# A change to a kernel

A Trainium2 kernel in Tile. Each change is traced through the code before it is run; then its result is given, and at the end why.

## The inputs

From the reference program:

~~~python
D_MODEL = 1024
BATCH = 1
SEQ = 1024
DEPTH = 1
GRID_W = 64
N_HEADS_A = 8
HEAD_DIM = 64
W_ATTN = N_HEADS_A * HEAD_DIM
WIN_H = 8
WIN_W = 16
N_BLOCKS_B = 8
BLOCK_W = 64
W_LRU = N_BLOCKS_B * BLOCK_W
CONV_W = 4
C_LRU = 8.0
SPLITS = (W_ATTN, W_ATTN, W_ATTN, W_ATTN, W_LRU, W_LRU, D_MODEL, D_MODEL)
D_IN = sum(SPLITS)
ALPHA = (2 * DEPTH) ** 0.25
BETA = (8 * DEPTH) ** -0.25
LN_EPS = 1e-5
kernel_name = "hybrid_natten_rglru_deepnorm_encoder"
_drawn_inputs = setup_inputs
def setup_inputs(seed: int = 0) -> dict:
    key = jax.random.key(seed)
    ks = jax.random.split(key, 16)
    f32 = jnp.float32
    D = D_MODEL
    x = jax.random.normal(ks[0], (BATCH, SEQ, D), f32)
    emb_ln_g = 1.0 + 0.01 * jax.random.normal(ks[1], (D,), f32)
    emb_ln_b = 0.01 * jax.random.normal(ks[2], (D,), f32)
    w_in = jax.random.normal(ks[3], (DEPTH, D, D_IN), f32) * D ** -0.5
    rpb = 0.1 * jax.random.normal(ks[4], (DEPTH, N_HEADS_A, 2 * WIN_H - 1, 2 * WIN_W - 1), f32)
    conv_w = jax.random.normal(ks[5], (DEPTH, CONV_W, W_LRU), f32) * CONV_W ** -0.5
    conv_b = 0.01 * jax.random.normal(ks[6], (DEPTH, W_LRU), f32)
    lru_gate_w = jax.random.normal(ks[7], (DEPTH, 2, 2, N_BLOCKS_B, BLOCK_W, BLOCK_W), f32) * BLOCK_W ** -0.5
    lru_gate_b = 0.01 * jax.random.normal(ks[8], (DEPTH, 2, 2, N_BLOCKS_B, BLOCK_W), f32)
    a_c = jax.random.uniform(ks[9], (DEPTH, 2, W_LRU), f32, 0.9, 0.999)
    a_base = a_c ** (1.0 / C_LRU)
    lru_lambda = jnp.log(a_base) - jnp.log1p(-a_base)
    w_branch_attn = jax.random.normal(ks[10], (DEPTH, W_ATTN, D), f32) * (W_ATTN ** -0.5) * BETA
    w_branch_lru = jax.random.normal(ks[11], (DEPTH, W_LRU, D), f32) * (W_LRU ** -0.5) * BETA
    b_merge = 0.01 * jax.random.normal(ks[12], (DEPTH, 2, D), f32)
    w_out = jax.random.normal(ks[13], (DEPTH, D, D), f32) * (D ** -0.5) * BETA
    ln_g = 1.0 + 0.01 * jax.random.normal(ks[14], (DEPTH, D), f32)
    ln_b = 0.01 * jax.random.normal(ks[15], (DEPTH, D), f32)
    return {"x": x, "emb_ln_g": emb_ln_g, "emb_ln_b": emb_ln_b, "w_in": w_in, "rpb": rpb,
            "conv_w": conv_w, "conv_b": conv_b, "lru_gate_w": lru_gate_w, "lru_gate_b": lru_gate_b,
            "lru_lambda": lru_lambda, "w_branch_attn": w_branch_attn, "w_branch_lru": w_branch_lru,
            "b_merge": b_merge, "w_out": w_out, "ln_g": ln_g, "ln_b": ln_b}
def setup_inputs(seed=0):
    import zlib
    import numpy as np
    out = dict(_drawn_inputs(seed))
    spreads = {}
    factors = {'emb_ln_g': 5.257,
     'emb_ln_b': 4.091,
     'rpb': 8.0,
     'conv_b': 5.943,
     'lru_gate_b': 64.0,
     'w_branch_attn': 3.997,
     'b_merge': 35.963,
     'ln_g': 33.115,
     'ln_b': 32.956}
    for name, (base, spread) in spreads.items():
        noise = np.random.default_rng([zlib.crc32(name.encode()), seed]).standard_normal(out[name].shape)
        drawn = base * np.exp(spread * noise) if base else spread * noise
        out[name] = __import__('jax').numpy.asarray(drawn.astype(out[name].dtype))
    for name, factor in factors.items():
        out[name] = (out[name] * factor).astype(out[name].dtype)
    return out
~~~

## The kernel

This version passes the check below. Parts that the changes do not touch are left out, as marked.

~~~python
import itertools
import math
from contextlib import ExitStack
import concourse.bass as bass
import concourse.tile as tile
from concourse import mybir
from concourse._compat import with_exitstack
from concourse.masks import make_identity
F32 = mybir.dt.float32
F32R = mybir.dt.float32r
AF = mybir.ActivationFunctionType
ALU = mybir.AluOpType
P = 128
S = 1024
D = 1024
NK = D // P
H = 8
DH = 64
GR, GC = 16, 64
NT = S // P
HALF = 512
ALPHA = 2.0 ** 0.25
EPS = 1e-5
TWICE = 4.0
C_LRU = 8.0
N_PAIR = 17
WARM = 18, 4, 6
CONV_AT = (14, 31, 52, 73)
GATE_AT = (21, 31, 42, 52, 63, 73, 84, 94)
LATE_AT = (109, 109, 110, 111, 112)
HEAD_AT = 116
LO_POOL = ("a11", "a22")
HI_POOL = ("a12", "s2", "s1", "s3", "s4")
U_PAIRS = (1, 6)
BLOCKS = (1, 0, 6, 2, 3, 4, 5, 7)
SCORES = (0, 1, 2, 5, 6, 7, 3, 4)
PV_LAG = 3
FILL = (16, 20, 20, 20, 20, 20, 20, 20, 12)
BIAS_W = 7 * P
SM_CW, SM_CB, SM_GB, SM_LAM, SM_BM, SM_N = 0, 16, 20, 36, 44, 60
HALVES = ((slice(0, 64), slice(64, P)), (slice(64, P), slice(0, 64)))
TILES = [(slice(0, GR), slice(8 * i, 8 * i + 8)) for i in range(NT)]
def near(t):
    return range(max(t - 1, 0), min(t + 2, NT))
def tiled(ap, n):
    return ap[:, n * HALF:(n + 1) * HALF].rearrange("p (j r c) -> p j r c", r=GR, c=8)
def gridded(ap, n):
    return ap.rearrange("p (r j c) -> p j r c", r=GR, c=8)[:, 4 * n:4 * n + 4]
@with_exitstack
def encoder_kernel(ctx, tc, x, gb1, gb, w_qk, w_v, w_s, w_ba, w_bb, w_gate, smalls, bias, w_out, out):
    nc = tc.nc
    V, A, G, PE, SP = nc.vector, nc.scalar, nc.gpsimd, nc.tensor, nc.sync
    def pool(name, side="left", **kw):
        return tc.alloc_tile_pool(name=name, bufs=1, side=side, reuse_waits="tile", **kw)
    ps0 = tc.alloc_tile_pool(name="ps0", bufs=4, space=bass.MemoryType.PSUM, reuse_waits="tile")
    psg = tc.alloc_tile_pool(name="psg", bufs=1, space=bass.MemoryType.PSUM, reuse_waits="tile")
    banks = [ps0]
    dram = tc.alloc_tile_pool(name="dram", bufs=1, space=bass.MemoryType.DRAM)
# ... lines 59 to 65 left out
    def bank(name):
        if turns:
            return banks[0].tile([P, HALF], F32, tag=next(turns[0]), bufs=2, name=name)
        if banks[0] is ps0:
            return ps0.tile([P, HALF], F32, tag=f"b{next(places)}", bufs=1, name=name)
        return banks[0].tile([P, HALF], F32, tag="bank", name=name)
    h_d = dram.tile([NT, P, D], F32, name="h_d")
    v_d = dram.tile([4, P, NT, 4 * DH], F32, name="v_d")
    q_d = dram.tile([H // 2, P, 2, S], F32, name="q_d")
    k_d = dram.tile([H // 2, P, 2, S], F32, name="k_d")
    rs_d = dram.tile([H, NT, P], F32, name="rs_d")
    za_d = dram.tile([4, P, S], F32, name="za_d")
    zb_d = dram.tile([4, P, S], F32, name="zb_d")
    yb_d = dram.tile([4, P, S], F32, name="yb_d")
    ga_d = dram.tile([NK, P, S], F32, name="ga_d")
    gb_d = dram.tile([NK, P, S], F32, name="gb_d")
    ident = cst.tile([P, P], F32, name="ident")
    make_identity(nc, ident[:])
    eps_t = cst.tile([P, 1], F32, name="eps_t")
    V.memset(eps_t[:], EPS)
    eps_z = cst.tile([P, 1], F32, name="eps_z")
    V.memset(eps_z[:], EPS * TWICE * TWICE)
    smh = cst.tile([P, SM_N], F32, name="smh")
    warm = cst.tile([P, 1], F32, name="warm")
    A.activation(warm[:], eps_t[:], AF.Sqrt)
    sm = cst.tile([P, SM_N], F32, name="sm")
    def pair(pl, shape, name, **kw):
        return [pl.tile(shape, F32R, name=f"{name}_{c}", **({**kw, "tag": kw["tag"] + c} if "tag" in kw else kw))
                for c in "hl"]
    B11 = pair(hb, [P, 4, HALF], "b11")
    B21 = pair(hb, [P, 4, HALF], "b21")
    B22 = pair(hb, [P, 4, HALF], "b22")
    B12 = pair(hb12, [P, 4, HALF], "b12")
    blocks = [[B11, B12], [B21, B22]]
    def lo_of(eng, lo, full, hi):
        eng.tensor_tensor(lo, full, hi.bitcast(F32), ALU.subtract)
    def mm3(o, ops, quantum=None, first=True, last=True):
        prods = [p for (lh, ll), (rh, rl) in ops for p in ((lh, rh), (ll, rh), (lh, rl))]
        for i, (a, b) in enumerate(prods):
            PE.matmul(o, a, b, start=first and i == 0, stop=last and i == len(prods) - 1,
                      skip_group_check=not (first and last))
            if quantum and i % quantum == quantum - 1:
                yield
    def run(gen):
        for _ in gen:
            pass
    OPS = ("a11", "a12", "s2", "s1", "s3", "s4", "a22")
    INTO = dict(s2="a11", s3="a11", a22="a11", s4="s1")
# ... lines 114 to 118 left out
    wv = [[wsp.tile([P, HALF], F32R, tag=t, bufs=2 if t == "a22" else 1, name=f"wv{c}{k}")
           for k, t in enumerate(v_tags[8 * c:8 * c + 8])] for c in range(2)]
    gb_t = [[wsp.tile([P, HALF], F32, tag=f"s{2 * z + c + 1}", name=f"gb{z}{c}") for c in range(2)] for z in range(2)]
    wvs = [hts[0].tile([P, 4, HALF], F32, tag="ht4" + c, name=f"wvs{c}") for c in "hl"]
    gb_row = hts[2].tile([16, P], F32, tag="ht1h", name="gb_row")
    gb_col = hts[2].tile([P, 16], F32, tag="ht1l", name="gb_col")
    zero = wsp.tile([P, P], mybir.dt.bfloat16, tag="a21", name="zero")
# ... lines 126 to 128 left out
    def qk_load(m):
        qk_s[m] = wpl.tile([P, NK, P], F32, tag="ws", bufs=1, name=f"wqk{m}_s")
        SP.dma_start(qk_s[m][:], w_qk[m])
    def qk_hi(m):
        qk_w[m] = pair(wpl, [P, NK, P], f"wqk{m}", tag="w", bufs=2)
        A.copy(qk_w[m][0][:], qk_s[m][:])
    def qk_lo(m):
        hi, lo = qk_w[m]
        lo_of(G, lo[:], qk_s.pop(m)[:], hi[:])
    def qk_prep(m):
        qk_hi(m)
        qk_lo(m)
    xs, sts = {}, {}
    def load_x(i):
        xs[i] = ln.tile([P, D], F32, tag="x", bufs=5, name=f"x{i}")
        if i < 2:
            for sl in halves:
                SP.dma_start(xs[i][:, sl], x[i][:, sl])
        else:
            SP.dma_start(xs[i][:], x[i])
    def load_wv(c):
        for part in ((0,), (1,)) if c == 0 else ((0, 1),):
            k = 2 * (c % 2) + part[0]
            SP.dma_start(wvs[c // 2][:, k:k + len(part), :], w_v[c][:, part[0]:part[-1] + 1])
    def wv_hi(k):
        A.copy(wv[0][k][:], wvs[k // 4][:, k % 4, :])
    def wv_lo(k):
        lo_of(G, wv[1][k][:], wvs[k // 4][:, k % 4, :], wv[0][k][:])
    def warm_up(n):
        for _ in range(n):
            PE.matmul(clock[:, :P], zero[:], zero[:], start=True, stop=True)
    gps = [[psg.tile([P, HALF], F32, name=f"gps{z}{c}") for c in range(2)] for z in range(2)]
    halves = [slice(c * HALF, (c + 1) * HALF) for c in range(2)]
    def gb_spread(z, c):
        for k in range(4):
            r = 8 * z + 4 * c + k
            PE.transpose(gps[z][c][:, k * P:(k + 1) * P], gb_col[:, r:r + 1].to_broadcast([P, P]), ident[:])
    def gb_copy(z, c):
        A.copy(gb_t[z][c][:], gps[z][c][:])
    def ln_stats(i):
        st, mv, e = (ln.tile([P, n], F32, tag=f"ln{n}{c}", bufs=2, name=f"ln{i}{c}")
                     for n, c in ((12, "t"), (2, "m"), (4, "e")))
        sts[i] = st, mv, e[:, 3:4], e[:, 0:3]
        sd, ve = sts[i][2:]
        for c in range(2):
            V.bn_stats(st[:, 6 * c:6 * c + 6], xs[i][:, halves[c]])
        V.bn_aggr(mv[:], st[:].rearrange("p (c s) -> p c s", c=2))
        V.tensor_scalar(ve[:, 0:1], mv[:, 1:2], EPS, -0.5, ALU.add, ALU.mult)
    def ln_root(i):
        st, mv, sd, ve = sts[i]
        A.activation(sd, mv[:, 1:2], AF.Sqrt, bias=eps_t[:])
    def ln_sums(i):
        ln_stats(i)
        ln_root(i)
    def ln_rstd(i):
        st, mv, sd, ve = sts[i]
        V.reciprocal(sd, sd)
        V.tensor_scalar(ve[:, 1:2], sd, sd, ve[:, 0:1], ALU.mult, ALU.mult)
        V.tensor_scalar(sd, ve[:, 1:2], 1.5, sd, ALU.add, ALU.mult)
    def ln_v(i, c):
        z, (st, mv, sd, ve), sl = xs[i], sts[i], halves[c]
        V.scalar_tensor_tensor(z[:, sl], z[:, sl], mv[:, 0:1], gps[0][c][:], ALU.subtract, ALU.mult)
        if c == 0:
            ln_rstd(i)
        V.scalar_tensor_tensor(z[:, sl], z[:, sl], sd, gps[1][c][:], ALU.mult, ALU.add)
    def ln_scale(i):
        z, (st, mv, sd, ve) = xs[i], sts[i]
        ln_rstd(i)
        V.tensor_scalar(ve[:, 2:3], mv[:, 0:1], -1.0, sd, ALU.mult, ALU.mult)
        A.activation(z[:], z[:], AF.Identity, bias=ve[:, 2:3], scale=sd)
    def ln_g(i):
        z = xs[i]
        for c in range(2):
            for w, op in enumerate((ALU.mult, ALU.add)):
                G.tensor_tensor(z[:, halves[c]], z[:, halves[c]], gb_t[w][c][:], op)
    def keep(i):
        SP.dma_start(h_d[i], xs[i][:])
    tps = {}
    def turn(i, kk):
        tp = tps[i, kk] = bank(f"tp{i}_{kk}")
        for k4 in range(4):
            k = 4 * kk + k4
            PE.transpose(tp[:, k4 * P:(k4 + 1) * P], xs[i][:, k * P:(k + 1) * P], ident[:])
    def ti(i):
        return slice((i % 4) * P, (i % 4 + 1) * P)
    def tp4(i, kk):
        return tps[i, kk][:].rearrange("p (k t) -> p k t", k=4)
    def turn_hi(i, kk):
        A.copy(blocks[kk][i // 4][0][:, :, ti(i)], tp4(i, kk))
    def turn_lo(i, kk):
        hi, lo = blocks[kk][i // 4]
        lo_of(V, lo[:, :, ti(i)], tp4(i, kk), hi[:, :, ti(i)])
    Ts = {}
    tt = {}
    def f(t, i):
        return t[:, :, ti(i)].bitcast(F32)
    def t_full(i):
        tag = ("a22", "a21", "a12", "a22")[i - 4]
        tt[i, 3] = wsp.tile([P, 4, P], F32, tag=tag, bufs=2 if tag == "a22" else 1, name=f"t3_{i}")[:]
        t12 = ln.tile([P, 2, 4, P], F32, tag="x", bufs=5, name=f"t12_{i}")
        tt[i, 1], tt[i, 2] = t12[:, 0], t12[:, 1]
        t1, t2, t3 = (tt[i, c] for c in (1, 2, 3))
        A.copy(t3, tp4(i, 0))
        V.tensor_tensor(t1, tp4(i, 0), f(B11[0], i), ALU.subtract)
        V.tensor_tensor(t1, t1, f(B11[1], i), ALU.subtract)
        V.tensor_tensor(t2, tp4(i, 1), t1, ALU.subtract)
        V.tensor_tensor(t3, tp4(i, 1), t3, ALU.subtract)
    def t_last(i):
        t4 = tt[i, 4] = tt[i, 2]
        V.tensor_tensor(t4, f(B21[0], i), t4, ALU.subtract)
        V.tensor_tensor(t4, t4, f(B21[1], i), ALU.add)
    def t_hi(i, *cs):
        for c in cs:
            A.copy(Ts[c][0][:, :, ti(i)], tt[i, c])
    def t_lo(i, *cs):
        for c in cs:
            lo_of(G, Ts[c][1][:, :, ti(i)], tt[i, c], Ts[c][0][:, :, ti(i)])
    vos, vn = {}, {}
    def v_part(i, kind, ks):
        if i not in vos:
            vos[i], vn[i] = bank(f"v{i}"), 0
        for k in ks:
            a = blocks[k // 4][i // 4][kind == "a"][:, k % 4, ti(i)]
            PE.matmul(vos[i][:], a, wv[kind == "w"][k][:], start=vn[i] == 0, stop=vn[i] == 23)
            vn[i] += 1
    outs = {}
    def v_hi(i):
        vs = outs["v", i] = ln.tile([P, H, 2, DH], F32R, tag="vs", bufs=2, name=f"vs{i}")
        A.copy(vs[:, :, 0, :], vos[i][:].rearrange("p (h d) -> p h d", d=DH))
    def v_lo(i):
        vs = outs["v", i]
        lo_of(V, vs[:, :, 1, :], vos.pop(i)[:].rearrange("p (h d) -> p h d", d=DH), vs[:, :, 0, :])
    def v_store(i):
        SP.dma_start(v_d[:, :, i, :].rearrange("h p c -> p h c"),
                     outs.pop(("v", i))[:].rearrange("p (h e) z d -> p h (e z d)", e=2).bitcast(F32))
    qos = {}
    def q_part(m, n, cols=slice(0, HALF)):
        if (m, n) not in qos:
            qos[m, n] = bank(f"q{m}_{n}")
        run(mm3(qos[m, n][:, cols], [([t[:, 4 * kk + k, :] for t in qk_w[m]], [t[:, k, cols] for t in blocks[kk][n]])
                                     for kk in range(2) for k in range(4)]))
    def q_hi(m, n):
        qs = outs["q", m, n] = ln.tile([P, 2, HALF], F32R, tag="vs", bufs=2, name=f"q{m}{n}")
        A.activation(qs[:, 0, :], qos[m, n][:], AF.Copy, scale=0.125)
    def q_lo(m, n):
        qs = outs["q", m, n]
        V.scalar_tensor_tensor(qs[:, 1, :], qos.pop((m, n))[:], 0.125, qs[:, 0, :].bitcast(F32), ALU.mult, ALU.subtract)
    def q_store(m, n):
        qs = outs.pop(("q", m, n))
        SP.dma_start(q_d[m][:, :, halves[n]], qs[:].bitcast(F32))
    s_a, s_w = {}, {}
    def s_load(p, *names):
        for z, o in enumerate(names if p < N_PAIR else ()):
            if p:
                t = wsp.tile([P, 4, P], F32, tag=o, bufs=2 if o == "a22" else 1, name=f"{o}_{p}f")[:]
            else:
                if z == 0:
                    place = dict(pool=ln, tag="x", bufs=5) if o == "a21" else dict(pool=wpl, tag="ws", bufs=1)
                    both = place.pop("pool").tile([P, 2, 4, P], F32, name=f"{o}_{p}f", **place)
                t = both[:, z]
            SP.dma_start(t, w_s[p, ("a11", "a21", "a12", "a22").index(o)])
            s_a[p, o] = t
    def s_sum(p, *names):
        for o in names if p < N_PAIR else ():
            a, b, op = dict(s1=("a21", "a22", ALU.add), s2=("s1", "a11", ALU.subtract),
                            s3=("a11", "a21", ALU.subtract), s4=("a12", "s2", ALU.subtract))[o]
            t = s_a[p, o] = wsp.tile([P, 4, P], F32, tag=o, name=f"{o}_{p}f")[:]
            V.tensor_tensor(t, s_a[p, a], s_a[p, b], op)
    def s_hi(p, o):
        if p < N_PAIR:
            s_w[p, o] = pair(wsp, [P, 4, P], f"w{o}_{p}", tag="w" + o)
            (G.tensor_copy if p and o in HI_POOL else A.copy)(s_w[p, o][0][:], s_a[p, o])
    def s_lo(p, o):
        if p < N_PAIR:
            hi, lo = s_w[p, o]
            lo_of(G if p and o in LO_POOL else V, lo[:], s_a[p, o], hi[:])
    K0, K1, KS, BOTH = range(4), range(4, 8), range(8), range(2)
    A.dma_start(gb_row[:], gb1.rearrange("o z (r f) -> (o z r) f", f=P))
    load_x(0)
    load_wv(0)
    load_wv(1)
    load_x(1)
    load_wv(2)
    load_wv(3)
    load_x(2)
    qk_load(0)
    load_x(3)
    load_x(4)
    SP.dma_start(sm[:], smalls)
    warm_up(WARM[0])
    PE.transpose(clock[:, 256:272], gb_row[:], ident[:16, :16])
    A.copy(gb_col[:], clock[:, 256:272])
    warm_up(WARM[1])
    for z, c in ((0, 0), (1, 0), (0, 1), (1, 1)):
        gb_spread(z, c)
    warm_up(WARM[2])
    ln_sums(0)
    wv_hi(0)
    wv_hi(1)
    ln_v(0, 0)
    turn(0, 0)
    turn_hi(0, 0)
    warm_up(WARM[2])
    v_part(0, "h", (0,))
    ln_v(0, 1)
    keep(0)
    load_x(5)
    turn(0, 1)
    wv_hi(2)
    wv_hi(3)
    turn_hi(0, 1)
    turn_lo(0, 0)
    wv_hi(4)
    wv_hi(5)
    ln_sums(1)
    turn_lo(0, 1)
    wv_hi(6)
    wv_hi(7)
    for k in KS:
        wv_lo(k)
    v_part(0, "h", (1,))
    v_part(0, "a", (0, 1))
    v_part(0, "h", (2,))
    v_part(0, "a", (2,))
    v_part(0, "w", (0,))
    v_part(0, "h", (3,))
    v_part(0, "a", (3,))
    v_part(0, "w", (1,))
    v_part(0, "h", (4, 5))
    v_part(0, "w", (2,))
    v_part(0, "a", (4, 5))
    for k in (6, 7):
        v_part(0, "h", (k,))
        v_part(0, "a", (k,))
    v_part(0, "w", (3, 4))
    ln_v(1, 0)
    ln_v(1, 1)
    keep(1)
    qk_load(1)
    load_x(6)
    turn(1, 0)
    turn_hi(1, 0)
    qk_prep(0)
    v_part(0, "w", (5,))
    v_part(1, "h", K0)
    turn(1, 1)
    turn_hi(1, 1)
    v_part(0, "w", (6,))
    ln_stats(2)
    turn_lo(1, 0)
    ln_root(2)
    for z in BOTH:
        gb_copy(z, 0)
    v_part(1, "w", K0)
    v_part(0, "w", (7,))
    v_hi(0)
    ln_scale(2)
    for z in BOTH:
        gb_copy(z, 1)
    turn_lo(1, 1)
    ln_g(2)
    v_part(1, "h", K1)
    v_part(1, "a", KS)
    v_part(1, "w", K1)
    ln_sums(3)
    q_part(0, 0, slice(0, 256))
    ln_v(3, 0)
    ln_v(3, 1)
    v_hi(1)
    qk_prep(1)
    psg.release()
    pst = tc.alloc_tile_pool(name="pst0", bufs=4, space=bass.MemoryType.PSUM, reuse_waits="tile")
    for c, pl in zip((4, 3, 1, 2), hts):
        Ts[c] = pair(pl, [P, 4, HALF], f"ht{c}", tag=f"ht{c}")
    T1, T2, T3, T4 = (Ts[c] for c in (1, 2, 3, 4))
    def turned_in(i, kk):
        banks[0] = pst
        turn(i, kk)
        turn_hi(i, kk)
        banks[0] = ps0
    def tile_in(i):
        for kk in BOTH:
            turned_in(i, kk)
    def tile_lo(i):
        for kk in BOTH:
            turn_lo(i, kk)
    def ln_next(i):
        ln_sums(i)
        ln_scale(i)
        ln_g(i)
    keep(2)
    keep(3)
    turned_in(2, 0)
    turned_in(3, 0)
    ln_sums(4)
    v_lo(0)
    v_store(0)
    turned_in(2, 1)
    turned_in(3, 1)
    ln_scale(4)
    ln_g(4)
    tile_lo(2)
    tile_lo(3)
    v_lo(1)
    v_store(1)
    load_x(7)
    ln_next(5)
    for kind in "hwa":
        v_part(2, kind, KS)
    keep(4)
    ln_next(6)
    v_hi(2)
    for kind in "hw":
        v_part(3, kind, KS)
    v_lo(2)
    v_store(2)
    keep(5)
    tile_in(4)
    tile_lo(4)
    ln_next(7)
    v_part(3, "a", KS)
    t_full(4)
    v_hi(3)
    v_lo(3)
    v_store(3)
    keep(6)
    q_part(0, 0, slice(256, HALF))
    tile_in(5)
    q_hi(0, 0)
    t_hi(4, 2, 1, 3)
    t_lo(4, 2, 1, 3)
    tile_lo(5)
    q_lo(0, 0)
    q_store(0, 0)
    keep(7)
    t_full(5)
    q_part(1, 0)
    q_hi(1, 0)
    q_lo(1, 0)
    q_store(1, 0)
    t_hi(5, 2, 1, 3)
    t_lo(5, 2, 1, 3)
    for kind in "hwa":
        v_part(4, kind, KS)
    tile_in(6)
    v_hi(4)
    tile_lo(6)
    v_lo(4)
    v_store(4)
    t_full(6)
    t_hi(6, 2, 1, 3)
    t_lo(6, 2, 1, 3)
    for kind in "hwa":
        v_part(5, kind, KS)
    s_load(0, "a11", "a12")
    tile_in(7)
    v_hi(5)
    tile_lo(7)
    v_lo(5)
    v_store(5)
    t_full(7)
    t_hi(7, 2, 1, 3)
    t_lo(7, 2, 1, 3)
    s_load(0, "a21", "a22")
    s_load(1, "a21")
    for kind in "hwa":
        v_part(6, kind, KS)
    v_hi(6)
    v_lo(6)
    v_store(6)
    s_load(1, "a12")
    s_sum(0, "s1", "s2", "s3", "s4")
    for kind in "hwa":
        v_part(7, kind, KS)
    v_hi(7)
    v_lo(7)
    v_store(7)
    s_load(1, "a11")
    for o in OPS[:3]:
        s_hi(0, o)
        s_lo(0, o)
    q_part(0, 1)
    for o in OPS[3:5]:
        s_hi(0, o)
        s_lo(0, o)
    q_hi(0, 1)
    q_lo(0, 1)
    q_store(0, 1)
    s_load(1, "a22")
    q_part(1, 1)
    for o in OPS[5:]:
        s_hi(0, o)
        s_lo(0, o)
    t_last(4)
    q_hi(1, 1)
    t_hi(4, 4)
    t_last(5)
    q_lo(1, 1)
    q_store(1, 1)
    for i in (5, 6, 7):
        if i > 5:
            t_last(i)
        t_hi(i, 4)
    for i in (7, 4, 5, 6):
        t_lo(i, 4)
    for pl in (ln, wpl, hb12, pst, ps0):
        pl.release()
    psd = tc.alloc_tile_pool(name="psd", bufs=1, space=bass.MemoryType.PSUM, reuse_waits="tile")
    banks[0] = tc.alloc_tile_pool(name="ps6", bufs=6, space=bass.MemoryType.PSUM, reuse_waits="tile")
    ev = pool("ev", "right")
    lru = pool("lru", "right")
    sp = lru.tile([P, 8], F32, name="sp")
    nsp = lru.tile([P, 8], F32, name="nsp")
    t0, t1, t2 = (lru.tile([P, 8], F32, name=f"sp{c}") for c in range(3))
    lam = sm[:, SM_LAM:SM_LAM + 8]
    def decay_rates():
        V.tensor_scalar(smh[:], sm[:], 0.5, None, ALU.mult)
        V.tensor_scalar(t0[:], lam, -1.0, None, ALU.mult)
        V.tensor_tensor(t0[:], lam, t0[:], ALU.min)
        A.activation(t0[:], t0[:], AF.Exp)
        yield
        V.tensor_scalar(t1[:], t0[:], 2.0, None, ALU.add)
        V.reciprocal(t1[:], t1[:])
        V.tensor_tensor(t0[:], t0[:], t1[:], ALU.mult)
        V.tensor_tensor(t1[:], t0[:], t0[:], ALU.mult)
        V.tensor_scalar(t2[:], t1[:], 1.0 / 21.0, 1.0 / 19.0, ALU.mult, ALU.add)
        yield
        for n in (17, 15, 13, 11, 9, 7, 5, 3, 1):
            V.tensor_tensor(t2[:], t2[:], t1[:], ALU.mult)
            V.tensor_scalar(t2[:], t2[:], 1.0 / n, None, ALU.add)
            if n in (13, 7, 1):
                yield
        V.tensor_tensor(t2[:], t2[:], t0[:], ALU.mult)
        V.tensor_scalar(t0[:], lam, -1.0, 0.0, ALU.mult, ALU.max)
        V.scalar_tensor_tensor(t0[:], t2[:], 2.0, t0[:], ALU.mult, ALU.add)
        V.tensor_scalar(sp[:], t0[:], C_LRU, None, ALU.mult)
        V.tensor_scalar(nsp[:], t0[:], -C_LRU, None, ALU.mult)
        yield
    ups, ucs, hsum = {}, {}, {}
    def take_u(m0):
        for m in (m0, m0 + 1):
            up = lru.tile([P, S + 3], F32, tag="up", bufs=2, name=f"up{m}")
            V.memset(up[:, 0:2], 0.0)
            V.memset(up[:, S + 2:S + 3], 0.0)
            ups[m] = up
        def consume(mi, n, add, o):
            dst = gridded(ups[m0 + mi][:, 2:2 + S], n)
            if add is None:
                A.copy(dst, tiled(o[:], 0))
            else:
                V.tensor_tensor(dst, tiled(add[:], 0), tiled(o[:], 0), ALU.add)
            return []
        return consume
    def take_zg(dst, m0, name, col=None):
        def consume(mi, n, add, o, c=None):
            c = o if c is None else c
            if add is not None:
                V.tensor_tensor(c[:], add[:], o[:], ALU.add)
            z = ev.tile([P, HALF], F32, tag="z", bufs=5, name=f"{name}{m0}{mi}{n}")
            def squash():
                bias = {} if col is None else dict(bias=smh[:, col + m0 + mi:col + m0 + mi + 1])
                A.activation(z[:], c[:], AF.Tanh, scale=0.5, **bias)
            def store():
                if col is None:
                    V.scalar_tensor_tensor(z[:], z[:], 1.0, c[:], ALU.add, ALU.mult)
                SP.dma_start(dst[m0 + mi][:, n * HALF:(n + 1) * HALF], z[:])
            return [squash, store]
        return consume
    def take_q():
        def consume(mi, n, add, o, c=None):
            c = o if c is None else c
            if add is not None:
                V.tensor_tensor(c[:], add[:], o[:], ALU.add)
            t = lru.tile([P, 2, HALF], F32R, tag=("us0", "r", "i", "us1")[2 * mi + n], name=f"q2{mi}{n}")
            def high():
                A.activation(t[:, 0, :], c[:], AF.Copy, scale=0.125)
            def store():
                V.scalar_tensor_tensor(t[:, 1, :], c[:], 0.125, t[:, 0, :].bitcast(F32), ALU.mult, ALU.subtract)
                SP.dma_start(q_d[2 + mi][:, :, halves[n]], t[:].bitcast(F32))
            return [high, store]
        return consume
    def take_k(m0):
        def consume(mi, n, add, o, c=None):
# ... lines 612 to 615 left out
            t = lru.tile([P, w], F32R, tag=tag, bufs=2, name=f"k{m0}{mi}{n}")
            hi, lo = t[:, :HALF], t[:, HALF:S]
            def high():
                A.copy(hi, c[:])
            def store():
                lo_of(V, lo, c[:], hi)
                SP.dma_start(k_d[m0 + mi][:, :, halves[n]], t[:, :S].rearrange("p (z f) -> p z f", z=2).bitcast(F32))
# ... lines 623 to 625 left out
    def at(slot, pos, f):
        todo.setdefault((slot, pos), []).append(f)
    def conv_stage(t, slot):
        cw = SM_CW + 4 * t
        def begin():
            uc = lru.tile([P, S], F32, tag="uc", bufs=2, name=f"uc{t}")
            gs = ev.tile([P, 4, P], F32, tag="z", bufs=5, name=f"gw{t}")
            SP.dma_start(gs[:], w_gate[t])
            ucs[t] = [uc, [None, None], None, gs]
            A.activation(uc[:], ups[t][:, 0:S], AF.Identity, bias=sm[:, SM_CB + t:SM_CB + t + 1], scale=sm[:, cw:cw + 1])
        def tap(j):
            uc = ucs[t][0]
            V.scalar_tensor_tensor(uc[:], ups[t][:, j:j + S], sm[:, cw + j:cw + j + 1], uc[:], ALU.mult, ALU.add)
        def split(b):
            uc, us = ucs[t][:2]
            own, other = HALVES[b]
            us[b] = lru.tile([P, S], F32R, tag=f"us{b}", name=f"us{t}_{b}")
            A.copy(us[b][own], uc[own])
        def split_lo(b):
            uc, us = ucs[t][:2]
            own, other = HALVES[b]
            lo_of(V, us[b][other], uc[own], us[b][own])
        def weights():
            gw = ucs[t][2] = pair(lru, [P, 4, P], f"gw{t}", tag="gw")
            A.copy(gw[0][:], ucs[t][3][:])
        def weights_lo():
            hi, lo = ucs[t][2]
            lo_of(G, lo[:], ucs[t][3][:], hi[:])
# ... lines 654 to 662 left out
    def gate_stage(t, d, slot):
        g = {}
        def gates(b):
            uc, us, gw, _ = ucs[t]
            if b == 0:
                for c in "ria":
                    g[c] = lru.tile([P, S], F32, tag=c, name=f"{c}{t}_{d}")
            o = psd.tile([P, 2, HALF], F32, tag="gates", name=f"g{t}{d}{b}")
            for n in range(2):
                for z, w in enumerate(gw):
                    PE.matmul(o[:, n, :], w[:, 2 * d + b, :], us[b][:, n * HALF:(n + 1) * HALF], start=z == 0, stop=z == 1)
            g["o"] = o[:].rearrange("p n f -> p (n f)")
        def sigmoid(b, c):
            own, other = HALVES[b]
            src = own if c == "r" else other
            col = SM_GB + (d * 2 + b) * 4 + t
            A.activation(g[c][own], g["o"][src], AF.Sigmoid, bias=sm[src, col:col + 1])
        def gated_input():
            G.tensor_tensor(g["i"][:], g["i"][:], ucs[t][0][:], ALU.mult)
        def decay():
            A.activation(g["a"][:], g["r"][:], AF.Exp, scale=nsp[:, d * 4 + t:d * 4 + t + 1])
        def growth():
            w = g["w"] = lru.tile([P, S], F32, tag="wh", bufs=2, name=f"w{t}_{d}")
            A.activation(w[:], g["r"][:], AF.Tanh, scale=sp[:, d * 4 + t:d * 4 + t + 1])
        def square():
            A.activation(g["r"][:], g["a"][:], AF.Square)
        def left():
            V.scalar_tensor_tensor(g["w"][:], g["r"][:], 1.0, g["w"][:], ALU.add, ALU.mult)
        def root():
            A.activation(g["w"][:], g["w"][:], AF.Sqrt)
        def tables():
            A.activation(warm[:], eps_t[:], AF.Sigmoid)
        def inputs():
            first = S - 1 if d else 0
            V.memset(g["w"][:, first:first + 1], 1.0)
            G.tensor_tensor(g["w"][:], g["i"][:], g["w"][:], ALU.mult)
        def scan():
            st = -1 if d else 1
            w = g["w"]
            V.tensor_tensor_scan(w[:, ::st], g["a"][:, ::st], w[:, ::st], 0.0, ALU.mult, ALU.add)
            if d == 0:
                hsum[t] = w
        def fetch():
            for n in range(2):
                zs = g["out", n] = ev.tile([P, HALF], F32, tag="z", bufs=5, name=f"zs{t}_{n}")
                SP.dma_start(zs[:], zb_d[t][:, n * HALF:(n + 1) * HALF])
        def total():
            V.tensor_tensor(hsum[t][:], g["w"][:], hsum[t][:], ALU.add)
        def gated(n):
            zs = g["out", n]
            V.tensor_tensor(tiled(zs[:], 0), gridded(hsum[t][:], n), tiled(zs[:], 0), ALU.mult)
            SP.dma_start(yb_d[t][:, n * HALF:(n + 1) * HALF], zs[:])
# ... lines 715 to 733 left out
    def late_pools():
        lru.release()
        late["wb"] = pool("wb", "right")
        late["ybp"] = pool("ybp", "right")
        late["yb"] = pair(late["ybp"], [P, 4, S], "yb")
        b_load(1, 0)
    def yb_load(t):
        SP.dma_start(late["yb"][1][:, t, :].bitcast(F32), yb_d[t])
    def yb_hi(t):
        hi, lo = late["yb"]
        A.copy(hi[:, t, :], lo[:, t, :].bitcast(F32))
    def yb_lo(t):
        hi, lo = late["yb"]
        lo_of(V, lo[:, t, :], lo[:, t, :].bitcast(F32), hi[:, t, :])
    def b_load(which, j):
        if j < NK:
            st = b_w[which, j] = ev.tile([P, 4, P], F32, tag="z", bufs=5, name=f"wb{which}{j}")
            SP.dma_start(st[:], (w_ba, w_bb)[which][j])
    def b_split(which, j, eng=None):
        if j < NK:
            st = b_w[which, j]
            hi, lo = b_w[which, j] = pair(late["wb"], [P, 4, P], f"wb{which}{j}", tag="wb", bufs=2)
            if eng is A:
                A.copy(hi[:], st[:])
            else:
                G.tensor_copy(hi[:], st[:])
            lo_of(G, lo[:], st[:], hi[:])
    def head_pool():
        for _ in range(2):
            hts.pop().release()
        late["hd"] = pool("hd", "right")
    def head_start():
        late["hd0"] = pool("hd0", "right")
        load_q(0)
    def load_q(h):
        hd = late["hd" if h % 2 else "hd0"]
        q = hd.tile([P, S], F32R, tag="qs", name=f"qs{h}")
        bt = hd.tile([P, BIAS_W], F32, tag="bias", name=f"bias{h}")
        SP.dma_start(q[:].bitcast(F32), q_d[h // 2][HALVES[h % 2][0]].rearrange("p z s -> (p z) s"))
        SP.dma_start(bt[:], bias[h])
        heads[h] = q, bt
    def load_k(h):
        k = late["hd"].tile([P, 2, S], F32R, tag="ks", bufs=2, name=f"ks{h}")
        SP.dma_start(k[:].rearrange("p z s -> p (z s)").bitcast(F32),
                     k_d[h // 2][HALVES[h % 2][0]].rearrange("p z s -> p (z s)").unsqueeze(1).to_broadcast([DH, 2, 2 * S]))
        heads[h] = heads[h][0], k, heads[h][1]
    def load_head(h):
        if h < H:
            load_q(h)
            load_k(h)
    def gates_a(j):
        return lambda: take_zg(ga_d, 2 * j, "ga", SM_BM)
    def gates_b(j):
        return lambda: take_zg(gb_d, 2 * j, "gb", SM_BM + 8)
# ... lines 788 to 809 left out
    RHS = dict(a11=B11, s2=T2, s3=T3, s1=T1, a12=B21, a22=T4, s4=B22)
    ue, ub, takers = {}, {}, {}
    def evacuate(p, k):
# ... lines 813 to 815 left out
        def u(c):
            ue[c] = ev.tile([P, HALF], F32, tag=f"u{c}", name=f"u{c}_{p}")
            return ue[c][:]
        x = bk["a11"]
        if k == 0:
            A.copy(u(1), x[:])
        elif k == 1:
            return take(0, 0, ue[1], bk["a12"])
        elif k == 2:
            A.copy(u(2), x[:])
        elif k == 3:
            A.copy(u(3), bk["s1"][:])
        elif k == 4:
            return take(1, 1, ue[3], x, **({} if p in U_PAIRS else dict(c=bank(f"c22_{p}"))))
# ... lines 830 to 834 left out
    def product(p, k):
        o = OPS[k]
        into = INTO.get(o, o)
        if into == o:
            ub[p][o] = bank(f"{o}_{p}")
        run(mm3(ub[p][into][:], [([t[:, c, :] for t in s_w[p, o]], [t[:, c, :] for t in RHS[o]]) for c in range(4)],
                first=into == o, last=o in ("a12", "s4", "a22")))
    mt = {}
    def g_load(which, j, n, **kw):
        if j < NK:
            g = mt[which, j, n] = ev.tile([P, HALF], F32, name=f"g{which}{j}{n}", **(kw or dict(tag="z", bufs=5)))
            SP.dma_start(g[:], (ga_d, gb_d)[which][j][:, n * HALF:(n + 1) * HALF])
    def b_group(which, j, n, y, o, ks=range(4)):
        yield from mm3(o[:], [([t[:, k, :] for t in b_w[which, j]], [t[k, n][:] if which == 0 else t[:, k, halves[n]] for t in y])
                              for k in ks],
                       quantum=1, first=ks[0] == 0, last=ks[-1] == 3)
    def b_gate(which, j, n, o):
        sl = slice(n * HALF, (n + 1) * HALF)
        g = mt.pop((which, j, n))
        if which == 1:
            m1 = late["m", j, n] = late["mp"].tile([P, HALF], F32, tag=f"m{j}{n}", name=f"m1{j}{n}")
            V.scalar_tensor_tensor(m1[:], g[:], 1.0, o[:], ALU.add, ALU.mult)
        else:
            V.scalar_tensor_tensor(o[:], g[:], 1.0, o[:], ALU.add, ALU.mult)
# ... lines 859 to 906 left out
    pst = tc.alloc_tile_pool(name="pst", bufs=1, space=bass.MemoryType.PSUM, reuse_waits="tile")
    yb = late["yb"]
    yap = pool("yap")
    ya = [{(k, n): yap.tile([P, HALF], F32R, tag=f"y{z}{k}{n}", name=f"ya{z}{k}{n}") for k in range(4) for n in BOTH}
          for z in BOTH]
    at0 = pool("at0")
    acc = [pst.tile([P, HALF], F32, tag=f"acc{g}", name=f"acc{g}") for g in range(2)]
    probs = [[at0.tile([P, P * len(near(t))], F32, name=f"p{z}_{t}") for t in range(NT)] for z in range(2)]
# ... lines 915 to 920 left out
    def load_v(hp):
        if hp < 4:
            vvs[hp] = at0.tile([P, NT, 2, 2 * DH], F32R, tag="vv", bufs=2, name=f"vv{hp}")
            SP.dma_start(vvs[hp][:].rearrange("p b e c -> p b (e c)").bitcast(F32), v_d[hp])
    def score(h, t):
        q, k, _ = heads[h]
        keys = slice(near(t).start * P, near(t).stop * P)
        o = scs[h, t] = pst.tile([P, HALF], F32, tag="s", bufs=2, name=f"s{h}_{t}")
        for z in range(2):
            PE.matmul(o[:, :P * len(near(t))], q[:, t * P:(t + 1) * P], k[:, z, keys], start=z == 0, stop=z == 1)
    def biased(h, t):
        w = P * len(near(t))
        b0 = 0 if t == 0 else 5 * P if t == NT - 1 else 2 * P
        if h not in sums:
            sums[h] = [at0.tile([P, NT], F32, tag=f"sum{c}", bufs=2, name=f"sum{c}{h}") for c in "ms"]
        o = scs.pop((h, t))
        s = scs[h, t] = at0.tile([P, 3 * P], F32, tag="sc", bufs=2, name=f"sc{h}_{t}")
        V.tensor_tensor_reduce(s[:, :w], o[:, :w], heads[h][2][:, b0:b0 + w], -1.0, 3.0e38, ALU.add, ALU.min,
                               accum_out=sums[h][0][:, t:t + 1])
    def exped(h, t):
        w = P * len(near(t))
        A.activation(probs[h % 2][t][:], scs.pop((h, t))[:, :w], AF.Exp, bias=sums[h][0][:, t:t + 1], scale=-1.0,
                     accum_out=sums[h][1][:, t:t + 1])
    def turned(h, b):
        tp = tps[h, b] = pst.tile([P, HALF], F32, tag="tp", bufs=2, name=f"pt{h}_{b}")
        for n, t in enumerate(near(b)):
            z = near(t).index(b)
            PE.transpose(tp[:, n * P:(n + 1) * P], probs[h % 2][t][:, z * P:(z + 1) * P], ident[:])
    def span(b):
        a = P if b in (4, 6) else 0
        return slice(a, a + P * len(near(b)))
    def turned_hi(h, b):
        pt = pts[h, b] = wide[b] if b in wide else pair(at0, [P, 3 * P], f"pt{h}_{b}", tag="pt", bufs=3)
        A.copy(pt[0][:, span(b)], tps[h, b][:, :P * len(near(b))])
    def turned_lo(h, b):
        pt = pts[h, b]
        lo_of(V, pt[1][:, span(b)], tps.pop((h, b))[:, :P * len(near(b))], pt[0][:, span(b)])
    def values(h, b):
        lo, hi = P * near(b).start, P * near(b).stop
        for z, pt in enumerate(pts.pop((h, b))):
            if b in (1, 6) and z == 0:
                cuts = [(b // 4, 0, 0, HALF)]
            elif b in (3, 4):
                cuts = [(0, 256, 0, 256), (1, 0, 256, 256)]
            else:
                cuts = [(b // 4, lo % HALF, P if b == 6 else 0, hi - lo)]
            for g, d, a, w in cuts:
                PE.matmul(acc[g][:, d:d + w], vvs[h // 2][:, b, h % 2, :], pt[:, a:a + w],
                          start=b in (1, 6) and z == 0, stop=z == 1 and b == (4, 7)[g])
    def finish_a(h, g):
        rsb["t", g] = ev.tile([P, HALF], F32, tag=f"u{1 + g}", name=f"pvt{h}_{g}")
        A.copy(rsb["t", g][0:64], acc[g][64:128, :])
    def finish_v(h, g):
        hp, e = divmod(h, 2)
        if hp not in attns:
            attns[hp] = at0.tile([P, S], F32, tag="attn", name=f"attn{hp}")
        V.tensor_tensor(attns[hp][64 * e:64 * e + 64, g * HALF:(g + 1) * HALF], acc[g][0:64, :], rsb["t", g][0:64], ALU.add)
    def sums_inverted(h):
        V.reciprocal(sums[h][1][:], sums[h][1][:])
    def sums_turned(h, tp):
        sums[h].append(tp)
        PE.transpose(tp[0:NT, 3 * P:], sums[h][1][:], ident[:])
    def sums_out(h):
        r = at0.tile([NT, P], F32, tag="rs", bufs=2, name=f"rs{h}")
        A.copy(r[:], sums[h][2][0:NT, 3 * P:])
        SP.dma_start(rs_d[h], r[:])
    def sums_in(h):
        hp, e = divmod(h, 2)
        if e == 0:
            rsb[hp] = at0.tile([P, S], F32, tag="rsb", name=f"rsb{hp}")
        row = rs_d[h].rearrange("t q -> (t q)").rearrange("(o f) -> o f", o=1)
        SP.dma_start(rsb[hp][64 * e:64 * e + 64, :], row.broadcast_to([64, S]))
    def load_za(hp):
        gates[hp] = at0.tile([P, S], F32, tag="za", name=f"za{hp}")
        SP.dma_start(gates[hp][:], za_d[hp])
    def gate(hp, n):
        G.tensor_tensor(gates[hp][:, halves[n]], gates[hp][:, halves[n]], rsb[hp][:, halves[n]], ALU.mult)
    def gated(h, n):
        hp = h // 2
        at_, (hi, lo) = attns[hp][:, halves[n]], [t[hp, n][:] for t in ya]
        G.tensor_tensor(at_, at_, gates[hp][:, halves[n]], ALU.mult)
        G.tensor_copy(hi, at_)
        lo_of(G, lo, at_, hi)
    def last_half(g):
        h, hp = H - 1, H // 2 - 1
        def product(n):
            at_ = attns[hp][:, halves[n]]
            V.tensor_tensor(at_, at_, gates[hp][:, halves[n]], ALU.mult)
            A.copy(ya[0][hp, n][:], at_)
        def low(n):
            lo_of(V, ya[1][hp, n][:], attns[hp][:, halves[n]], ya[0][hp, n][:])
        if g == 0:
            return [lambda: finish_a(h, 0), lambda: finish_v(h, 0)]
        return [lambda: (finish_a(h, 1), product(0)), lambda: (finish_v(h, 1), low(0)), lambda: (product(1), low(1))]
    pending = []
    def filler():
        for j in range(1, NK):
            after = (1, j + 1) if j + 1 < NK else (0, 0)
            if j > 1:
                b_load(*after)
            for n in range(2):
                g_load(1, j + 1, n)
                o = pst.tile([P, HALF], F32, tag="mb", bufs=2, name=f"mb1{j}{n}")
                yield from b_group(1, j, n, yb, o)
                pending.append(lambda j=j, n=n, o=o: b_gate(1, j, n, o))
                if n == 0:
                    pending.append(lambda after=after: b_split(*after))
# ... lines 1028 to 1030 left out
    for unit in range(-NT, H * NT + PV_LAG):
        h, c = divmod(unit, NT)
        before, b = divmod(unit - 1, NT)
# ... lines 1034 to 1080 left out
        if unit == H * NT:
# ... lines 1082 to 1085 left out
            def w_load(o, c):
                k, n = ("b11", "b12", "b21", "b22").index(o) // 2 * 4 + c, int(o[2]) - 1
                t = raw[o, c] = wop.tile([P, HALF], F32, tag=f"{o}{c}", name=f"w{o}_{c}")
                SP.dma_start(t[:], w_out[k * P:(k + 1) * P, halves[n]])
# ... lines 1090 to 1098 left out
    def job(slot, f, *args):
        jobs.setdefault(slot, []).append(lambda: f(*args))
    RING = ("mb", "mb", "s", "tp", "acc0", "s", "tp", "acc1")
    def ring(slot, name):
        tag = RING[slot % 8]
        return pst.tile([P, HALF], F32, tag=tag, bufs=1 if tag[0] == "a" else 2, name=name)
    def place(key, pl, tag, kind=F32R, **kw):
        return pl.tile([P, HALF], kind, tag=tag, name="".join(map(str, key)), **kw)
    def high(o, c, src, pl, tag, **kw):
        t = hi[o, c] = place((o, "h", c), pl, tag, **kw)
        A.copy(t[:], src)
    def low(o, c, src, pl, tag, eng=V):
        t = lo[o, c] = place((o, "l", c), pl, tag)
        lo_of(eng, t[:], src, hi[o, c][:])
    def minus(out_, a, b, eng=V):
        eng.tensor_tensor(out_, a, b, ALU.subtract)
    def merge(slot):
        j, n = divmod(slot, 2)
        c, o, m = j % 4, got[slot], late["m", j, n]
        b_gate(0, j, n, o)
        dst = m if j < 4 and n else o
        V.tensor_tensor(dst[:], o[:], m[:], ALU.add)
    def split(slot):
        j, n = divmod(slot, 2)
        c, o, m = j % 4, got[slot], late["m", j, n]
        if n == 0:
            name = ("a11", "a12")[j // 4]
            high(name, c, o[:], ap, f"{name}h{c}")
            A.copy(m[:], o[:])
        elif j >= 4:
            high("a22", c, o[:], late["mp"], f"m{j}1")
    def split_lo(slot):
        j, n = divmod(slot, 2)
        c = j % 4
        if j < 4 and n:
            t = raw["s3", c] = place(("s3", c), ap, f"s3l{c}", F32)
            minus(t[:], late["m", c, 0][:], late["m", c, 1][:], G)
            return
        name = (("a11",), ("a12", "a22"))[j // 4][n]
        if name == "a12":
            low(name, c, late["m", j, 0][:], ap, f"{name}l{c}", G)
        else:
            low(name, c, got[slot][:], ap, f"{name}l{c}")
    def second(c, o):
        V.tensor_tensor(late["m", c, 1][:], late["m", c, 1][:], o[:], ALU.add)
        minus(o[:], o[:], raw["s3", c][:])
        high("s2", c, o[:], late["mp"], f"m{c}0")
    def fourth(c, o):
        low("s2", c, o[:], ap, f"s2l{c}")
        minus(o[:], late["m", c + 4, 0][:], o[:])
        high("s4", c, o[:], late["mp"], f"m{c + 4}0")
    def fourth_lo(c, o):
        low("s4", c, o[:], wop, f"s4l{c}")
# ... lines 1152 to 1165 left out
    def t1(c):
        t = raw["t1", c] = place(("t1", c), wop, f"t1{c}", F32)
        minus(t[:], raw["b12", c][:], raw["b11", c][:], G)
    def t2(c):
        t = raw["t2", c] = place(("t2", c), yap, f"y0{c}1", F32)
        minus(t[:], raw["b22", c][:], raw["t1", c][:], G)
    def t3(c):
        t = raw["t3", c] = raw["b12", c]
        minus(t[:], raw["b22", c][:], t[:], G)
    def t4(c):
        t = raw["t4", c] = raw["b21", c]
        minus(t[:], t[:], raw["t2", c][:])
    def w_high(o, c, pl, tag, **kw):
        high(o, c, raw[o, c][:], pl, tag, **kw)
    spare, homes = [(wop, "spare")], {}
    def w_low(o, c, full, *home):
        homes[o, c] = spare.pop()
        spare.append(home)
        low(o, c, full[:], *homes[o, c], G)
    def z_load(p, r, n, pl, tag, **kw):
        z = zs[p, r, n] = pl.tile([P, HALF], F32, tag=tag, name=f"z{p}{r}{n}", **kw)
        SP.dma_start(z[:], h_d[p + 4 * r][:, halves[n]])
    def gb_load(c, n):
        t = gbs[c, n] = late["wb"].tile([P, HALF], F32, tag="wb" + "hl"[c], bufs=2, name=f"gb{c}{n}")
        SP.dma_start(t[:], gb[n][:, c, :])
# ... lines 1191 to 1226 left out
    def small(name, n, tag, bufs):
        return zp.tile([P, n], F32, tag=tag, bufs=bufs, name=name)
    def seen(p, r, n, src):
        pieces = [slice(0, 256), slice(256, HALF)] if (p, r) == (3, 1) else [slice(0, HALF)]
        if (p, r) not in stats:
            stats[p, r] = small(f"st{p}{r}", 12 * len(pieces), f"st{len(pieces)}", 7)
        st = stats[p, r]
        for c, part in enumerate(pieces):
            c += n * len(pieces)
            V.bn_stats(st[:, 6 * c:6 * c + 6], src[:, part])
# ... lines 1237 to 1253 left out
    def mean_var(p, r):
        mv = small(f"mv{p}{r}", 2, "mv", 2)
        V.bn_aggr(mv[:], stats[p, r][:].rearrange("p (c s) -> p c s", s=6))
        return mv
    late_pieces = slice(0, 256), slice(256, HALF)
    def last_piece(c):
        part, o = late_pieces[c], late["y", c]
        V.tensor_tensor(banksW[3][:, part], zs[3, 1, 0][:, part], o[:, :256], ALU.add)
        for _ in range(3):
            yield
        V.bn_stats(stats[3, 1][:, 6 * c:6 * c + 6], banksW[3][:, part])
    def finished(p, r):
        mv = mean_var(p, r)
        sd, ve = newton(mv, f"{p}{r}", last_piece(0) if (p, r) == (2, 1) else iter(()), A)
        A.activation(ve[:, 1:2], ve[:, 2:3], AF.Copy, scale=sd[:])
        def normal(dst, n, part=slice(0, HALF)):
            A.activation(dst[:, part], zs[p, r, n][:, part], AF.Identity, bias=ve[:, 1:2], scale=sd[:])
        def scaled_on(n, *ops, part=slice(0, HALF)):
            z = zs[p, r, n][:, part]
            for c in ops:
                G.tensor_tensor(z, z, gbs[c, n][:, part], (ALU.mult, ALU.add)[c])
        def stored(n):
            SP.dma_start(out[p + 4 * r][:, halves[n]], zs[p, r, n][:])
        if (p, r) == (2, 1):
# ... lines 1278 to 1282 left out
            def right_half():
                normal(zs[p, r, 1], 1, slice(0, 384))
                normal(banksW[p], 1, slice(384, HALF))
                scaled_on(1, 0, 1, part=slice(0, 384))
            def right_rest():
                finish(p, r, slice(384, HALF))
                stored(1)
            late["right"] = right_half, right_rest
# ... lines 1291 to 1298 left out
    IN_BANK = {(0, 0): 33, (1, 0): 34, (0, 1): 37}
    def finish(p, r, part=slice(0, HALF)):
        w, z = banksW[p][:, part], zs[p, r, 1][:, part]
        V.tensor_tensor(w, w, gbs[0, 1][:, part], ALU.mult)
        V.tensor_tensor(z, w, gbs[1, 1][:, part], ALU.add)
    def finished_in_bank(p, r):
        finish(p, r)
        z = zs[p, r, 1]
        SP.dma_start(out[p + 4 * r][:, halves[1]], z[:])
    for (p, r), slot in IN_BANK.items():
        job(slot, finished_in_bank, p, r)
    def begun(z, o):
        V.scalar_tensor_tensor(z[:], z[:], ALPHA * TWICE, o[:], ALU.mult, ALU.add)
    def added(z, o):
        V.tensor_tensor(z[:], z[:], o[:], ALU.add)
    def first(p):
        begun(zs[p, 0, 0], banksX[p])
    def upper_left(p):
        added(zs[p, 0, 0], banksW[p])
        seen(p, 0, 0, zs[p, 0, 0])
    def upper_right(p):
        added(zs[p, 0, 1], banksW[p])
        seen(p, 0, 1, zs[p, 0, 1])
        finished(p, 0)
    def lower_right(p):
        if p < 3:
            added(zs[p, 1, 1], banksX[p])
            seen(p, 1, 1, zs[p, 1, 1])
            return
        x = banksX[p]
        begun(zs[p, 1, 0], x)
        V.tensor_tensor(x[:], zs[p, 1, 1][:], x[:], ALU.add)
        seen(p, 1, 1, x)
    def lower_left(p):
        begun(zs[p, 1, 0], banksX[p])
        seen(p, 1, 0, zs[p, 1, 0])
        finished(p, 1)
    FIRST = [("a11", "b11"), ("a12", "b21"), ("s2", "t2")]
    REST = [("s1", 0), ("s1", 1), ("s4", 0), ("s4", 1), ("s1", 2), ("s3", 0), ("s4", 2), ("a22", 0), ("s1", 3), ("s3", 1),
            ("s4", 3), ("a22", 1), ("s3", 2), ("s3", 3), ("a22", 2), ("a22", 3)]
    OTHER = dict(s1="t1", s4="b22", s3="t3", a22="t4")
    plan = [(a, b, p) for a, b in FIRST for p in range(4)] + [(a, OTHER[a], p) for a, p in REST]
    EVAC = dict(a11=first, a12=upper_left, s2=lambda p: begun(zs[p, 0, 1], banksX[p]),
                s1=lambda p: begun(zs[p, 1, 1], banksW[p]), s4=upper_right, s3=lower_right, a22=lower_left)
    for n, (a, b, p) in enumerate(plan[:-1]):
        jobs.setdefault(17 + n, []).insert(0, lambda a=a, p=p: EVAC[a](p))
    def o_product(a, b, p, o, cols=slice(0, HALF), **kw):
        rows = slice(p * P, (p + 1) * P)
        run(mm3(o, [((hi[a, c][:, rows], lo[a, c][:, rows]), (hi[b, c][:, cols], lo[b, c][:, cols])) for c in range(4)],
                **kw))
    def last_product(c):
        late["y", c] = ring(c, f"y{c}")
        o_product("a22", "t4", 3, late["y", c][:, :256], late_pieces[c])
    for slot in range(16 + len(plan)):
# ... lines 1353 to 1359 left out
        if slot == 16:
            zp = pool("zp")
            eps_h = zp.tile([P, 1], F32, name="eps_h")
# ... lines 1363 to 1391 left out
    p, x, w = 3, banksX[3], banksW[3]
    pieces = [(0, slice(0, 256)), (0, slice(256, HALF)), (1, slice(0, HALF))]
    mv = mean_var(p, 1)
    def scaled():
        late["right"][0]()
        for n, part in pieces:
            o = (w, x)[n][:, part]
            V.scalar_tensor_tensor(o, o, mv[:, 0:1], gbs[0, n][:, part], ALU.subtract, ALU.mult)
            yield
# ... lines 1401 to 1409 left out
def _bias_layout():
# ... lines 1411 to 1413 left out
    R = np.arange(GR)[:, None, None, None, None]
# ... lines 1415 to 1424 left out
def kernel(**inputs):
# ... lines 1426 to 1468 left out
    for name, a in args.items():
        a = np.ascontiguousarray(a)
        arrays[f"in_{name}_dram"] = a
        aps.append(nc.dram_tensor(f"in_{name}_dram", a.shape, mybir.dt.from_np(a.dtype), kind="ExternalInput").ap())
    o = nc.dram_tensor("out_0_dram", (NT, P, D), F32, kind="ExternalOutput").ap()
# ... lines 1474 to 1483 left out
~~~

## The check

Each version is built for the chip and then run in the instruction-level simulator with its race detector on. The run must end, and the outputs must be finite and agree with the reference within bounds. A version can fail by a data race, a semaphore race, a deadlock, NaN or inf, wrong values, a read of memory that it has not written, or a refusal by the build. The simulator fills memory that was never written with NaN and refuses most reads of bytes that still belong to an earlier tile. Tile gives a tile its slot at its first write; tiles of one tag take their slots in the order in which the code first writes them, while other ready work may be reordered; a deadlock over slots is found when the kernel is built. The race detector takes semaphore waits and drains, with what follows from them, as order. Queue order serves between TensorE's matmuls and transposes, except in the row-tile case below; on another engine it does not order a compute instruction's write after an earlier compute instruction's read, whatever the distance. It also counts as data races, when nothing orders them, two engines on one PSUM bank and 32-partition quadrant, reads included; two matmuls from different row tiles of one tiling mode into one bank and quadrant; and two Pool instructions in which different Q7 cores both read or both write the same 16 partitions, the cores being counted from each operand's start partition. A wait on an engine's compute instruction covers its earlier compute instructions. Most reads of SBUF or PSUM bytes last written under another tensor's name are refused, padding included.

## Change 1, to the kernel above

~~~diff
--- before.py
+++ after.py
@@ -327,9 +327,11 @@
     wv_hi(1)
     ln_v(0, 0)
     turn(0, 0)
-    turn_hi(0, 0)
-    warm_up(WARM[2])
-    v_part(0, "h", (0,))
+    for ks in (slice(0, 2), slice(2, 4)):
+        A.copy(B11[0][:, ks, ti(0)], tp4(0, 0)[:, ks])
+    warm_up(2)
+    v_part(0, "h", (0, 1))
+    v_part(0, "w", (0,))
     ln_v(0, 1)
     keep(0)
     load_x(5)
@@ -346,21 +348,19 @@
     wv_hi(7)
     for k in KS:
         wv_lo(k)
-    v_part(0, "h", (1,))
-    v_part(0, "a", (0, 1))
     v_part(0, "h", (2,))
-    v_part(0, "a", (2,))
-    v_part(0, "w", (0,))
+    v_part(0, "a", (0, 1, 2))
     v_part(0, "h", (3,))
+    v_part(0, "w", (1,))
     v_part(0, "a", (3,))
-    v_part(0, "w", (1,))
-    v_part(0, "h", (4, 5))
+    v_part(0, "h", (4,))
     v_part(0, "w", (2,))
+    v_part(0, "h", (5,))
     v_part(0, "a", (4, 5))
-    for k in (6, 7):
-        v_part(0, "h", (k,))
-        v_part(0, "a", (k,))
-    v_part(0, "w", (3, 4))
+    v_part(0, "w", (3,))
+    v_part(0, "h", (6,))
+    v_part(0, "a", (6,))
+    v_part(0, "h", (7,))
     ln_v(1, 0)
     ln_v(1, 1)
     keep(1)
@@ -369,7 +369,8 @@
     turn(1, 0)
     turn_hi(1, 0)
     qk_prep(0)
-    v_part(0, "w", (5,))
+    v_part(0, "a", (7,))
+    v_part(0, "w", (4, 5))
     v_part(1, "h", K0)
     turn(1, 1)
     turn_hi(1, 1)
@@ -380,14 +381,14 @@
     for z in BOTH:
         gb_copy(z, 0)
     v_part(1, "w", K0)
-    v_part(0, "w", (7,))
-    v_hi(0)
     ln_scale(2)
     for z in BOTH:
         gb_copy(z, 1)
     turn_lo(1, 1)
     ln_g(2)
     v_part(1, "h", K1)
+    v_part(0, "w", (7,))
+    v_hi(0)
     v_part(1, "a", KS)
     v_part(1, "w", K1)
     ln_sums(3)
~~~

### Trace

1. The diff, hunk by hunk.
- Hunk 1: `turn_hi(0, 0)` becomes two `A.copy` calls into `B11[0][:, ks, ti(0)]` from `tp4(0, 0)[:, ks]`, with `ks` = 0:2 and 2:4. `warm_up` drops from 6 to 2 matmuls into `clock`. `v_part(0, "h", (0,))` becomes `(0, 1)`. `v_part(0, "w", (0,))` is now issued here, before `ln_v(0, 1)`. Touched: bank `tp0_0`, bank `v0` in `ps0`, `B11[0]`, `wv[0][0]`, `wv[0][1]`, `wv[1][0]`.
- Hunk 2: the products of tile 0 after the `wv_lo` loop are reordered; `("w", 0)`, `("h", 1)`, `("a", 7)` and `("w", 4)` leave this stretch. Touched: `vos[0]`, `vn[0]`, `B11`, `B21`, `wv`.
- Hunk 3: `v_part(0, "w", (5,))` becomes `("a", 7)` and `("w", 4, 5)`, after `qk_prep(0)`.
- Hunk 4: `v_part(0, "w", (7,))` and `v_hi(0)` move down to after `v_part(1, "h", K1)`. Touched: `vos[0]`, tag `vs` of `ln`.

2. Operands of `v_part`. The lines are `a = blocks[k // 4][i // 4][kind == "a"][:, k % 4, ti(i)]` and `PE.matmul(vos[i][:], a, wv[kind == "w"][k][:], start=vn[i] == 0, stop=vn[i] == 23)`.
- Kind "h" reads the high activation block and `wv[0][k]`.
- Kind "a" reads the low activation block and `wv[0][k]`.
- Kind "w" reads the high activation block and `wv[1][k]`.
`wv[0][k]` is written by `wv_hi(k)`: `A.copy(wv[0][k][:], wvs[k // 4][:, k % 4, :])`. `wv[1][k]` is written by `wv_lo(k)`: `lo_of(G, wv[1][k][:], wvs[k // 4][:, k % 4, :], wv[0][k][:])`.

3. The split copy. `tp4(0, 0)` views the bank `[128, 512]` as `[128, 4, 128]`. Trip one copies `[:, 0:2]`, PSUM columns 0 to 255, into `B11[0][:, 0:2, 0:128]`. Trip two copies columns 256 to 511 into `B11[0][:, 2:4, 0:128]`. Both sides are `[128, 2, 128]`. `blocks[0][0]` is `B11`, so the two trips cover exactly what `turn_hi(0, 0)` wrote. ScalarE may read PSUM and write SBUF, and the operand is fp32 at element-aligned offsets.
Can the first copy meet the transposes `k4` = 2, 3 still writing the same bank? The Trainium skill, PSUM — Partial Sum Buffer, states that two engines on one bank and quadrant collide even at disjoint columns. All four transposes of `turn(0, 0)` are written before both copies and target the one tile `tp0_0`; Tile serialises a same-bank pair of two engines within one tensor. The copies therefore follow the last transpose. The later reader `turn_lo(0, 0)` on VectorE reads `hi[:, :, ti(0)]`, which depends on both copies, so it cannot overlap them. The bank stays clear.

4. `warm_up(2)` writes `clock[:, :P]` twice with `start=True, stop=True`, from `zero`. Its neighbours on TensorE are the transposes of `turn(0, 0)` and the first `v0` matmul, which target other tiles. Four fewer matmuls remove no wait that data depends on, since the printed code reads `clock` only at columns 256 to 271, earlier. The lines that define `clock` and fill `zero` are left out.

5. `v_part(0, "h", (0, 1))`. With `vn[0]` = 0, k = 0: `B11[0][:, 0, 0:128]` against `wv[0][0]`, `start=True`. With `vn[0]` = 1, k = 1: `B11[0][:, 1, 0:128]` against `wv[0][1]`. Are both written beforehand? `wv_hi(0)` and `wv_hi(1)` stand before `ln_v(0, 0)`, and the first split copy writes k = 0 and 1. Both reads have an earlier writer under their own name.

6. `v_part(0, "w", (0,))` in hunk 1, `vn[0]` = 2. The stationary operand is `B11[0][:, 0, 0:128]`, written in step 3. The moving operand is `wv[1][0]`. Who writes `wv[1][0]` before this line? From the loads on, the program order up to here is: loads, `warm_up`, the transpose of `gb_row` into `clock`, the copy into `gb_col`, `warm_up`, `gb_spread`, `warm_up`, `ln_sums(0)`, `wv_hi(0)`, `wv_hi(1)`, `ln_v(0, 0)`, `turn(0, 0)`, two copies, `warm_up(2)`, two "h" matmuls. None of these has `wv[1]` as output. The only printed writer is `wv_lo`, called in `for k in KS: wv_lo(k)`, which the diff leaves after `wv_hi(7)`, some fifteen calls further down. In the earlier version the first "w" product stood after that loop.
Dependencies are drawn from program order, so this matmul has no earlier write to wait on, and `wv_lo(0)` becomes a write after this read. The tile is declared with `wsp.tile([P, HALF], F32R, tag=t, ...)` and gets its slot at its first write, which has not occurred when the read is traced. `v_tags` is left out, so the slot and its earlier tenant cannot be named. Whatever the slot, its 2048 bytes per partition hold nothing written under the name `wv10`. The matmul reads a tile before its first write, on every schedule.

7. Count of products for tile 0 after the change.
- "h": 0, 1 | 2, 3, 4, 5, 6, 7, eight in all.
- "a": 0, 1, 2 | 3 | 4, 5 | 6 | 7, eight in all.
- "w": 0 | 1 | 2 | 3 | 4, 5 | 6 | 7, eight in all.
The total is 24. `vn[0]` is 3 on entering hunk 2; that stretch issues 6 "h", 7 "a" and 3 "w", 16 matmuls, giving 19. Hunk 3 takes 19, 20, 21; `("w", 6)` takes 22; `("w", 7)` takes 23 with `stop=True`. The count agrees with the constant 23.

8. Writers for hunks 2 and 3. "a" with k = 0 to 3 reads `B11[1]`, written by `turn_lo(0, 0)`; k = 4 to 7 reads `B21[1]`, written by `turn_lo(0, 1)`. "h" with k = 4 to 7 reads `B21[0]` from `turn_hi(0, 1)` and `wv[0][4..7]` from `wv_hi(4..7)`. "w" with k = 1 to 7 follows the `wv_lo` loop. All of these writers precede the loop's end. `("a", 7)` now follows `turn_hi(1, 0)`, which writes `B11[0]` at columns 128 to 255, a different block from the `B21[1]` it reads. No further early read appears.

9. Hunk 4, slots and groups. The groups `v0` and `v1` were interleaved before and remain so, a little longer; each is a whole `[128, 512]` fp32 bank, so the `start` of `v1` clears bits in its own bank only. Does the longer life of `v0` block a bank request? The sequence of `bank()` calls is unchanged: `tp0_0`, `v0`, `tp0_1`, `tp1_0`, `v1`, `tp1_1`. Between the old and new place of `v_hi(0)` stand `ln_scale(2)`, `gb_copy`, `turn_lo(1, 1)`, `ln_g(2)` and `v_part(1, "h", K1)`, and none calls `bank`. `v0` is last read by `v_lo(0)`, which did not move. On tag `vs`, `bufs=2`, `vs0` is still written before `vs1`, and `v_hi(0)` follows the `stop` matmul. `places` is left out. No cycle shows in the printed lines.

10. Weighing. The split copy, the shorter warm-up, the count of 24 and the slot order all close. One fault remains: `v_part(0, "w", (0,))` reads `wv[1][0]` ahead of `wv_lo(0)`, its only printed writer. It is certain on every schedule and is the third `v0` matmul, so it comes before any NaN or wrong value it would feed into `v_d`. A race is unlikely to come first, because the later write is ordered after the read. The builder may object to a read of a tile with no slot, but that does not follow from the printed lines. The forecast is a read of unwritten memory.

Verdict before the run: it reads memory that it has not written, or goes out of bounds (chance of passing: 3 in 100).

### Result

The version read memory that it had not written, or went out of bounds.

~~~text
RuntimeError: Attempt to read data for sbuf tensor wv10_136 (id: 28) accessed memory that's uninitialized
~~~

## Trying a fix

Step 6 found this fault: `wv10` in the message is `wv[1][0]`, the operand of the hoisted `v_part(0, "w", (0,))`. Its writer `wv_lo(0)` must come first; moving that call keeps every new product in place.

~~~diff
--- before.py
+++ after.py
@@ -332,4 +332,5 @@
     warm_up(2)
     v_part(0, "h", (0, 1))
+    wv_lo(0)
     v_part(0, "w", (0,))
     ln_v(0, 1)
@@ -347,5 +348,5 @@
     wv_hi(6)
     wv_hi(7)
-    for k in KS:
+    for k in KS[1:]:
         wv_lo(k)
     v_part(0, "h", (2,))
~~~

`wv_lo(0)` needs only `wvs[0]` and `wv[0][0]`, both written earlier, and each low tile is still written once. The product count stays 24. The first write of `wv10` now precedes those of `wv[0][2]` to `wv[0][7]`; with `v_tags` left out, a slot conflict is possible but unlikely, since all sixteen tiles are likely live together. A further fault hidden behind the early stop remains the main risk. Chance of passing: 90 in 100.

The patched version passed the check.

The run confirms that one early `wv_lo(0)` suffices, with `KS[1:]` keeping one write per tile; the patched version was not run on a chip. The patch cures the fault and keeps every product where the change put it. The third `v0` matmul now waits for `wv_lo(0)` on GpSimd. Moving that "w" product below the loop would also do, but gives up its early place.

## Why change 1 failed

Two rules meet here: Tile draws dependencies from program order, and the check refuses most reads of bytes not yet written, a matmul's operands among them. In the passing kernel the same call stood after the loop over `wv_lo`, which protected it.

A chip would be harmed too (not run): `wv_lo(0)` is ordered after the read, so the matmul would add a product with stale SBUF bytes into `v0`, which reaches `v_d` for tile 0.

The trace in hindsight. Step 6 decided it: the missing earlier writer was the fault that the run reported. The counts of step 7 hold: 3 + 16 + 3 + 1 + 1 = 24. Step 4 rested on left-out lines for `clock` and `zero`, step 9 on `places`; each said so. Step 6 named `v_tags` as left out, but its conclusion holds whatever the slot. The result settles the doubt in step 10: the build accepted the early read and the simulator refused it. The patched version keeps the split copy, `warm_up(2)` and the moved `v_hi(0)`, so the conclusions of steps 3, 4 and 9 hold for the check.

To carry over. When a change moves an instruction earlier in program order, resolve each operand that it reads to its tile (here `kind == "w"` selects `wv[1][k]`) and confirm that the calls writing the bytes it reads still stand above the new position.
